# A change to a kernel

A Trainium2 kernel in raw Bass. Each change is traced through the code before it is run; then its result is given, and at the end why.

## The inputs

From the reference program:

~~~python
D_MODEL = 1024
BATCH = 1
SEQ = 512
DEPTH = 1
DEC_BATCH = 8
DEC_SEQ = 4
PAST_LEN = 2048
PAGE_SIZE = 128
SSD_HEADS = 8
SSD_HEAD_DIM = 64
SSD_INNER = SSD_HEADS * SSD_HEAD_DIM
SSD_GROUPS = 2
SSD_STATE = 128
SSD_CONV = 4
SSD_CHUNK = 128
CONV_DIM = SSD_INNER + 2 * SSD_GROUPS * SSD_STATE
ATT_HEADS = 8
ATT_HEAD_DIM = 64
ATT_INNER = ATT_HEADS * ATT_HEAD_DIM
IDX_HEADS = 8
IDX_DIM = 64
TOPK_MAX = 256
Q_BLOCK = 128
N_BUCKETS = 32
MAX_DISTANCE = 128
MEM_TOKENS = 256
MEM_HEADS = 4
MEM_HEAD_DIM = 128
MEM_INNER = MEM_HEADS * MEM_HEAD_DIM
PEER_HEADS = 8
PEER_KEYS = 128
PEER_EXPERTS = PEER_KEYS * PEER_KEYS
PEER_HALF = 128
PEER_QDIM = 2 * PEER_HALF
PEER_TOPK = 16
PEER_BLOCK = 128
MIX_WIDTH = SSD_INNER + ATT_INNER
IN_SPLITS = (SSD_INNER, CONV_DIM, SSD_HEADS, ATT_INNER, ATT_INNER, ATT_INNER, IDX_HEADS * IDX_DIM, IDX_DIM, IDX_HEADS)
IN_COLS = sum(IN_SPLITS)
ALPHA = (2.0 * DEPTH) ** 0.25
BETA = (8.0 * DEPTH) ** -0.25
LN_EPS = 1e-5
~~~

The reference program's inputs, by name, type and shape:

~~~text
x_prompt: float32 [1, 512, 1024]
mem_prompt: float32 [1, 256, 1024]
x_sample: float32 [8, 4, 1024]
cache_k: float32 [161, 128, 8, 64]
cache_v: float32 [161, 128, 8, 64]
cache_kidx: float32 [161, 128, 64]
cache_mem_k: float32 [8, 256, 4, 128]
cache_mem_v: float32 [8, 256, 4, 128]
state_ssm: float32 [8, 8, 64, 128]
state_conv: float32 [8, 3, 1024]
page_table: int32 [8, 16]
w_in: float32 [1024, 3664]
conv_w: float32 [4, 1024]
conv_b: float32 [1024]
dt_bias: float32 [8]
a_log: float32 [8]
d_skip: float32 [8]
ssd_norm_w: float32 [512]
rel_bias: float32 [32, 8]
w_out: float32 [1024, 1024]
ln1_g: float32 [1024]
ln1_b: float32 [1024]
w_cq: float32 [1024, 512]
w_ck: float32 [1024, 512]
w_cv: float32 [1024, 512]
w_co: float32 [512, 1024]
ln2_g: float32 [1024]
ln2_b: float32 [1024]
peer_wq: float32 [1024, 2048]
peer_subkeys: float32 [8, 2, 128, 128]
peer_u: float32 [16384, 1024]
peer_v: float32 [16384, 1024]
ln3_g: float32 [1024]
ln3_b: float32 [1024]
~~~

## The kernel

This version passes the check below. Parts that the changes do not touch are left out, as marked.

~~~python
import itertools
from contextlib import ExitStack
import numpy as np
import concourse.bass as bass
from concourse import mybir
F32 = mybir.dt.float32
F32R = mybir.dt.float32r
I32 = mybir.dt.int32
U32 = mybir.dt.uint32
ALU = mybir.AluOpType
ACT = mybir.ActivationFunctionType
AX_X = mybir.AxisListType.X
P = 128
D = 1024
KD = D // P
SEQ, NB, TS = 512, 8, 4
NS = NB * TS
NT = SEQ + NS
HALF = NT // 2
NTILE = SEQ // P + 1
STILE = NTILE - 1
H, HD = 8, 64
CONV = 1024
NPAGE, PAGE = 16, 128
PAST = NPAGE * PAGE
NKEY = PAST + NS
NBUCKET = 32
KV_RING, KV_STEP = 12, 256
MH, MD, MEM = 4, 128, 256
# ... lines 30 to 38 left out
S_KI, S_DT, S_WI, NSMALL = 0, 64, 72, 80
# ... lines 40 to 44 left out
PART = 512 + NS
# ... lines 46 to 62 left out
    def __call__(self, ins, sem=None):
        sem = self.own if sem is None else sem
        self.count_up(ins, sem)
        self.eng.wait_ge(sem, self.count[id(sem)])
class Ctx:
    def __init__(self, nc, A):
        self.nc, self.A = nc, A
        self.stack, self.sems = ExitStack(), []
        self.psum = self.stack.enter_context(nc.psum_tensor("psum", [P, 8, 512], F32))
        self.bank = [self.psum[:, i] for i in range(8)]
    def pair(self, i):
        return self.psum[:, 2 * i:2 * i + 2, 0:HALF]
    def keep(self, stack, name, shape, side="left"):
        return stack.enter_context(self.nc.sbuf_tensor(name, shape, F32, side=side))
    def sem(self, name, software_dma=False):
        s = self.nc.alloc_semaphore(name)
        if not software_dma:
            self.sems.append(s)
        return s
# ... lines 82 to 104 left out
    V, nk, last = c.nc.vector, (t + 1) * P, min(256, SEQ // 4) // 8
# ... lines 106 to 119 left out
def load_unit(c, eng, n):
# ... lines 121 to 124 left out
    for j in range(pages):
        at = (g * (NB // 2) + b) * NPAGE + q * pages + j
        page = eng.value_load(c.ptab[0:1, at:at + 1], min_val=0, max_val=src.shape[0] - 1)
        eng.dma_start(kv_slot(c, n)[:, j * 512:(j + 1) * 512],
                      src[bass.ds(page, 1)].rearrange("a p n -> p (a n)")).then_inc(c.kv_in[n % KV_RING], 16)
# ... lines 130 to 132 left out
        half = slice(HD * (b % 2), HD * (b % 2) + HD)
# ... lines 134 to 136 left out
def stage_front(c):
    nc, A, bank = c.nc, c.A, c.bank
    RING = 3
    NROWS = (NB + 1) * (TS + 3)
    with ExitStack() as es:
        def sb(name, shape, dt=F32):
            return es.enter_context(nc.sbuf_tensor(name, shape, dt))
# ... lines 144 to 183 left out
        NKC, HB, HT = PAST // 512, NB // 2, H * TS
# ... lines 185 to 198 left out
        x_in = [c.sem(f"x_in{k}") for k in range(KD)]
# ... lines 200 to 226 left out
        at = {name: g for g, name in enumerate(slots)}
# ... lines 228 to 232 left out
        with nc.Block() as block:
            @block.sync
            def _(sp):
# ... lines 236 to 245 left out
                for k in range(KD):
                    sp.dma_start(xT[:, k], A["xT"][:, k]).then_inc(x_in[k], 16)
# ... lines 248 to 286 left out
                sp.wait_ge(ix["idx_mm"], 2 * (NKC + 1))
# ... lines 288 to 298 left out
                sp.wait_ge(c.ki_in, 16 * KIDX_SP * NPAGE)
                sp.wait_ge(s["store"], 32)
            @block.tensor
            def _(pe):
# ... lines 303 to 315 left out
                def small():
                    dst = [take(("small", q)) for q in range(2)]
                    pe.wait_ge(f["wsmall_in"], 16)
                    for k in range(KD):
                        pe.wait_ge(x_in[k], 16)
# ... lines 321 to 325 left out
                def small_rows():
                    dst = take(("smallrow",))
                    pe.wait_ge(f["emptied"], at[("small", 1)] + 1)
# ... lines 329 to 388 left out
                def turn(t):
# ... lines 390 to 395 left out
                    ins.then_inc(s["tr_mm"], 1)
# ... lines 397 to 443 left out
                def new_states():
# ... lines 445 to 448 left out
                    pe.wait_ge(s["xdd_ready"], NTILE)
# ... lines 450 to 469 left out
                def sample_index():
                    pe.wait_ge(ix["q_ready"], 1)
                    pe.wait_ge(c.ki_in, 16 * KIDX_SP * NPAGE)
                    pe.wait_ge(c.ki_in_pool, 16 * (NB - KIDX_SP) * NPAGE)
# ... lines 474 to 488 left out
                    pe.wait_ge(s["ynT_ev"], NTILE)
# ... lines 490 to 494 left out
                def sample_sums():
                    pe.wait_ge(ix["w_ready"], 1)
                    pe.wait_ge(ix["relu"], 2 * (NKC + 1))
# ... lines 498 to 576 left out
            def _(act):
# ... lines 578 to 663 left out
                def sample_past():
                    act.wait_ge(f["bias_st"], 16)
                    act.wait_ge(ix["sel_mm"], 1)
                    nc.scalar.activation(c.scores[:, 0:512], bank[4][:], ACT.Copy).then_inc(ix["past"], 1)
# ... lines 668 to 723 left out
                act.wait_ge(s["yn_ready"], NTILE)
# ... lines 725 to 743 left out
            def _(dve):
# ... lines 745 to 800 left out
                for t in range(NTILE):
# ... lines 802 to 806 left out
                    dve.wait_ge(s["tr_mm"], t + 1)
# ... lines 808 to 872 left out
                def accumulate(t):
                    nk, sc = (t + 1) * P, score[t]
                    link(V.tensor_scalar(wi, c.small[:, t, S_WI:S_WI + H], H ** -0.5, None, ALU.mult))
# ... lines 876 to 886 left out
                def sample_queries():
# ... lines 888 to 890 left out
                    for half in range(2):
                        for i in range(2):
                            lo = HD * i
                            src = (c.qiT[:, :, SEQ:NT] if i == half else c.swapped[:])[lo:lo + HD]
# ... lines 895 to 898 left out
                    link(V.tensor_tensor(wx, c.small[0:NS, STILE, S_WI:S_WI + H].unsqueeze(2)
                                         .to_broadcast([NS, H, TS]),
                                         t_sel[0:NS].unsqueeze(1).to_broadcast([NS, H, TS]), ALU.mult), ix["wx"])
                def sample_weights():
# ... lines 903 to 907 left out
                    link(V.memset(c.scores[:, 512:PART], NOT_CAUSAL))
                def sample_list():
                    dve.wait_ge(ix["sel_mm"], 1)
                    new = c.scores[P - NS:P, 512:PART]
# ... lines 912 to 914 left out
                    link(V.tensor_copy(c.left, c.scores[:, 0:PART]))
# ... lines 916 to 929 left out
            def _(pool):
# ... lines 931 to 944 left out
                pool.dma_start(A["kidx_p"].rearrange("(t p) n -> p t n", p=P),
                               c.small[:, 0:STILE, S_KI:S_KI + HD]).then_inc(store, 16)
                pool.dma_start(A["kidx_s"], c.small[0:NS, STILE, S_KI:S_KI + HD]).then_inc(store, 16)
                pool.wait_ge(c.pt_in, 16)
                pool.wait_ge(f["filled"], at[("z", 4)] + 1)
                load_kidx(c, pool, 2 * NPAGE, 4 * NPAGE, c.ki_in_pool)
# ... lines 951 to 953 left out
                load_kidx(c, pool, 4 * NPAGE, 6 * NPAGE, c.ki_in_pool)
# ... lines 955 to 957 left out
                for lo in (0, HD):
                    pool.dma_start(c.swapped[lo:lo + HD], c.qiT[HD - lo:P - lo, :, SEQ:NT]).then_inc(c.swap_in, 16)
                for j in range(5):
# ... lines 961 to 966 left out
                    if j == 0:
                        pool.wait_ge(ix["idx_mm"], 2 * (NKC + 1))
                        for n in range(5, KV_RING, 2):
# ... lines 970 to 979 left out
                pool.wait_ge(c.ki_in_pool, 16 * (NB - KIDX_SP) * NPAGE)
def stage_attention(c):
    nc, A, bank = c.nc, c.A, c.bank
    NTP = SEQ // P
    BW = 2 * P
    HT, HB = H * TS, NB // 2
    NKC = PAST // 512
    KS = KV_STEP
    NST = PAST // KS
    UP = KS // PAGE
    NP_NEW = NKC * 512
    stop_k = SAMPLE_K
    with ExitStack() as es:
        def sb(name, shape, dt=F32):
            return es.enter_context(nc.sbuf_tensor(name, shape, dt))
        T = sb("Tbias", [P, H, BW])
        L = sb("logits", [P, 2, SEQ])
        E = sb("probs", [P, 2, SEQ])
        PT = sb("probsT", [P, 2, NTP, P])
        mx, den, rden = sb("mx", [P, 2, H]), sb("den", [P, 2, H]), sb("rden", [P, H])
        o = sb("att", [P, 512])
        LS = sb("logitsS", [P, 2, NKEY])
        farb = sb("far_bias", [P, 1])
        scS, wk, vals = c.scores[:, 0:PART], c.left, c.vals
        mskS, eqS, preS = sb("mskS", [P, PART]), sb("eqS", [P, PART]), sb("prefixS", [P, PART])
        thr, Tb = sb("thr", [NS, 1]), sb("thr_all", [P, 1])
# ... lines 1006 to 1011 left out
        trow, oh, omask, tsum = (k_of[n] for n in ("t_rows", "bucket_keys", "out_mask", "t_sum"))
        same, earlier = k_of["same_token"], k_of["earlier_part"]
        relbS = sb("relbS", [TS * NBUCKET, H])
        RB = sb("RB", [TS * NBUCKET, HB, H, TS])
        Q = sb("Qblk", [P, 2, 4, HB, H, TS])
        PTS = sb("PTS", [P, NPAGE + 1, P])
        low5, ngm, denS, rdenS = sb("mxS", [P, 2, NKC + 1]), *(sb(n, [P, 2]) for n in ("ngm", "denS", "rdenS"))
        Om = sb("OmS", [P, 2, 512])
        spare = PTS[0:NS].rearrange("p k n -> p (k n)").rearrange("p (m n) -> p m n", n=P)
        vs, Ma, Mb = (spare[:, lo:hi].rearrange("p a n -> p (a n)").rearrange("p (i n) -> p i n", n=stop_k)
                      for lo, hi in ((0, 6), (6, 10), (10, 14)))
# ... lines 1023 to 1029 stand in the diff
        def slot(n):
            return kv_slot(c, n)
        def arrived(n):
            return c.kv_in[n % KV_RING], 16 * UP * (n // KV_RING + 1)
        def unit(kind, i, b):
            return (kind * 2 * NST + i) * HB + b
        def used(i):
            return (z["log_mm"], i + 1 + i // NST) if i < 2 * NST else (v_used, i - 2 * NST + 1)
        def load_units(eng, parity, first, end):
            for n in range(first + parity, end, 2):
                eng.wait_ge(*used((n - KV_RING) // HB))
                load_unit(c, eng, n)
        NU = 4 * NST * HB
        with nc.Block() as block:
            @block.sync
            def _(sp):
                sp.dma_start(packed[:], A["att_const"]).then_inc(z["c_in"], 16)
                sp.dma_start(relbS[:], A["rel_bias_rows"]).then_inc(z["c_in"], 16)
# ... lines 1048 to 1053 stand in the diff
            @block.tensor
            def _(pe):
                def qk(t, h):
                    n, half, nk = t * H + h, slice(HD * (h % 2), HD * (h % 2) + HD), (t + 1) * P
# ... lines 1058 to 1061 left out
                def attend(t, between):
                    def turn(h):
                        n = t * H + h
                        pe.wait_ge(s["exp"], n + 1)
                        if n >= 2:
                            pe.wait_ge(s["pt"], n - 1)
# ... lines 1068 to 1070 left out
                        ins.then_inc(s["tr_mm"], 1)
                    def pv(h):
                        pe.wait_ge(s["pt"], t * H + h + 1)
# ... lines 1074 to 1076 left out
                        ins.then_inc(s["pv_mm"], 1)
                    if t:
# ... lines 1079 to 1083 left out
                        pe.wait_ge(z["masked"], NKC + 1)
# ... lines 1085 to 1094 left out
                def turn_out(t):
                    pe.wait_ge(s["att"], t + 1)
                    pe.wait_ge(s["pt"], (t + 1) * H)
# ... lines 1098 to 1104 left out
                def k_step(i):
                    g, q = i // NST, i % NST
                    m = g * (NST + 1) + q
# ... lines 1108 to 1111 left out
                    near = q - (NST - 2)
# ... lines 1113 to 1117 left out
                    for k in range(4):
                        for b in range(HB):
                            kk = slot(unit(0, i, b)).rearrange("p (j k n) -> p k j n", j=UP, k=4)
# ... lines 1121 to 1124 left out
                    if q == NST - 1:
                        m += 1
                        pe.wait_ge(z["logit"], m - 1)
                        nc.tensor.matmul(bank[5 + m % 2][:, 0:NS], RB[:].rearrange("k b h t -> k (b h t)"),
                                         oh[:, 512:PART], start=True, stop=False)
                        for k in range(4):
                            ins = nc.tensor.matmul(bank[5 + m % 2][:, 0:NS],
                                                   Q[:, g, k].rearrange("p b h t -> p (b h t)"), c.kT[:, k, SEQ:NT],
# ... lines 1133 to 1139 left out
                def sample_masks(g):
                    pe.wait_ge(z["mask"], 1)
                    pe.wait_ge(z["logit"], (g + 1) * (NST + 1))
                    if g == 0:
                        pe.wait_ge(s["pt"], H)
                    else:
                        pe.wait_ge(z["pt"], 5)
                    for q in range(NKC + 1):
                        n, part = g * (NKC + 1) + q, min(q, NKC - 1)
                        if n >= 2:
                            pe.wait_ge(z["masked"], n - (q > 0))
                        w, at = (512, 0) if q < NKC else (NS, 512)
# ... lines 1152 to 1156 left out
                def sample_turn(g):
                    pe.wait_ge(z["exp"], g + 1)
                    pe.wait_ge(z["masked"], (g + 1) * (NKC + 1))
                    pe.wait_ge(z["logit"], 2 * (NST + 1))
                    for q in range(5):
                        if 5 * g + q >= 2:
                            pe.wait_ge(z["pt"], 5 * g + q - 1)
                        for k in range(4 * q, min(4 * q + 4, NPAGE + 1)):
                            m = P if k < NPAGE else NS
                            ins = nc.tensor.transpose(bank[5 + (5 * g + q) % 2][0:m, (k % 4) * P:(k % 4 + 1) * P],
                                                      LS[:, g, k * P:k * P + m], c.ident[:])
                        ins.then_inc(z["tr_mm"], 1)
                def v_step(i):
# ... lines 1170 to 1175 stand in the diff
                        for b in range(HB):
# ... lines 1177 to 1187 stand in the diff
                        ins = nc.tensor.matmul(bank[5 + 2 * g][:, k * HB * TS:(k + 1) * HB * TS], Om[:, g, k * P:(k + 1) * P], tsum[:],
                                               start=True, stop=True)
                    ins.then_inc(z["ot_mm"], 1)
                far_bias()
# ... lines 1192 to 1213 left out
                for i in range(12, 2 * NST):
# ... lines 1215 to 1217 left out
            def _(act):
                def attend(t, between={}):
                    nk = (t + 1) * P
                    def exp(h):
                        n = t * H + h
                        act.wait_ge(s["logit"], n + 1)
                        if n >= 2:
                            act.wait_ge(s["tr_mm"], n - 1)
                        nc.scalar.activation(E[:, h % 2, 0:nk], L[:, h % 2, 0:nk], ACT.Exp, scale=-1.0,
                                             bias=mx[:, t % 2, h:h + 1],
                                             accum_out=den[:, t % 2, h:h + 1]).then_inc(s["exp"], 1)
                    def spread(h):
                        n = t * H + h
                        act.wait_ge(s["tr_mm"], n + 1)
                        if n >= 2:
                            act.wait_ge(s["pv_mm"], n - 1)
                        nc.scalar.activation(PT[:, h % 2, 0:t + 1], bank[2 + h % 2][:, 0:nk].rearrange(
                            "p (k q) -> p k q", q=P), ACT.Copy).then_inc(s["pt"], 1)
                    if t >= 2:
                        act.wait_ge(s["att"], t - 1)
                    for pair in range(4):
                        exp(2 * pair)
                        exp(2 * pair + 1)
# ... lines 1241 to 1251 left out
                def logits(i):
                    g, q = i // NST, i % NST
                    m = g * (NST + 1) + q
                    act.wait_ge(z["log_mm"], m + 1)
                    dst = LS[:, g, q * KS:(q + 1) * KS]
                    if q < NST - 2:
# ... lines 1258 to 1261 left out
                    if q == NST - 1:
                        m += 1
                        act.wait_ge(z["log_mm"], m + 1)
                        nc.scalar.activation(LS[:, g, PAST:NKEY], bank[5 + m % 2][:, 0:NS],
                                             ACT.Copy).then_inc(z["logit"], 1)
                def sample_exp(g):
                    act.wait_ge(z["max"], g + 1)
                    nc.scalar.activation(LS[:, g], LS[:, g], ACT.Exp, scale=-1.0, bias=ngm[:, g:g + 1],
# ... lines 1270 to 1276 stand in the diff
                        if q < 4:
                            nc.scalar.activation(PTS[:, 4 * q:4 * q + 4],
                                                 bank[5 + n % 2][:].rearrange("p (k r) -> p k r", k=4),
                                                 ACT.Copy).then_inc(z["pt"], 1)
                        else:
                            nc.scalar.activation(PTS[0:NS, NPAGE], bank[5 + n % 2][0:NS, 0:P],
                                                 ACT.Copy).then_inc(z["pt"], 1)
                def sample_out(g):
                    act.wait_ge(z["ot_mm"], g + 1)
                    at = SEQ + HB * TS * g
                    nc.scalar.activation(c.mixedT[:, 4:8, at:at + HB * TS],
                                         bank[5 + 2 * g][:, 0:4 * HB * TS]
                                         .rearrange("p (k r) -> p k r", k=4), ACT.Copy).then_inc(z["ot"], 1)
# ... lines 1290 to 1307 left out
            def _(dve):
                V = nc.vector
                link = Link(dve, d_own)
                def sample_setup():
# ... lines 1312 to 1316 left out
                    for g in range(2):
                        at = SEQ + g * HB * TS
# ... lines 1319 to 1327 left out
                def last_rounds(first, end):
                    pick_rounds(c, link, c.sc_last[:], STILE - 1, first, end)
                def attend(t, after={}):
                    nk = (t + 1) * P
                    far = max(0, nk - BW)
                    for h in range(H):
                        n = t * H + h
                        dve.wait_ge(s["qk_mm"], n + 1)
                        if n >= 2:
                            dve.wait_ge(s["exp"], n - 1)
# ... lines 1338 to 1344 left out
                        link(V.tensor_tensor_reduce(out=by_tile(l[:, 0:nk]), in0=by_tile(l[:, 0:nk]),
                                                    in1=mask_of(c, t), scale=-1.0, scalar=3e38, op0=ALU.add,
                                                    op1=ALU.min, accum_out=mx[:, t % 2, h:h + 1]), s["logit"])
# ... lines 1348 to 1350 left out
                def scale_out(t):
                    dve.wait_ge(s["exp"], (t + 1) * H)
                    link(V.reciprocal(rden[:], den[:, t % 2]))
                    dve.wait_ge(s["pv_mm"], (t + 1) * H)
                    if t:
                        dve.wait_ge(s["attT_mm"], t)
                    link(V.tensor_tensor(o[:].rearrange("p (h d) -> p h d", h=H),
                                         bank[4][:].rearrange("p (h d) -> p h d", h=H),
                                         rden[:].unsqueeze(2).to_broadcast([P, H, HD]), ALU.mult), s["att"])
                def sample_threshold():
# ... lines 1361 to 1375 left out
                    for i, op in enumerate((ALU.is_gt, ALU.is_equal)):
# ... lines 1377 to 1379 left out
                    link(V.tensor_tensor_scan(preS[:], c.ones[:, 0:1].to_broadcast([P, PART]), eqS[:], 0.0,
# ... lines 1381 to 1388 left out
                def mask_logits(g):
                    for q in range(NKC + 1):
                        n = g * (NKC + 1) + q
                        dve.wait_ge(z["mask_mm"], n + 1)
                        w = 512 if q < NKC else NS
                        part = LS[:, g, q * 512:q * 512 + w]
                        link(V.tensor_tensor_reduce(out=part, in0=part, in1=bank[((7, 3), (6, 5))[g][q % 2]][:, 0:w], scale=-1.0,
                                                    scalar=3e38, op0=ALU.add, op1=ALU.min,
                                                    accum_out=low5[:, g, q:q + 1]), z["masked"])
                    link(V.tensor_reduce(ngm[:, g:g + 1], low5[:, g], AX_X, ALU.min), z["max"])
# ... lines 1399 to 1405 stand in the diff
                    sample_rounds(c, link, first, end)
                F = ROUNDS_IN_FRONT
                rounds(F, F + 2)
                sample_setup()
# ... lines 1410 to 1424 left out
def layer_norm(c, link, r, mv, n, gb, out, pre, sqrt_done, count, done):
    V = c.nc.vector
    for q in range(2):
        link(V.bn_stats(mv[0:n, 6 * q:6 * q + 6], r[0:n, q * 512:(q + 1) * 512]))
    link(V.bn_aggr(mv[0:n, 12:14], mv[0:n, 0:12]))
    link(V.tensor_scalar(mv[0:n, 14:15], mv[0:n, 13:14], EPS, None, ALU.add), pre)
    link.eng.wait_ge(sqrt_done, count)
# ... lines 1432 to 1437 stand in the diff
    nc, A, bank = c.nc, c.A, c.bank
    mkT, mv_ = c.mkT, c.mv
    last = NTILE - 1
    with ExitStack() as es:
        def sb(name, shape, dt=F32):
            return es.enter_context(nc.sbuf_tensor(name, shape, dt))
        w = c.G[:].rearrange("p (k n) -> p k n", k=KD)
        x = sb("x_rows", [P, 2, D])
        wcq = sb("w_cq", [P, KD, 512])
        wco = sb("w_co", [P, MH, D])
        mkS = w.rearrange("p b (h m) -> p b h m", h=MH)
        spare = c.mixedT[:].rearrange("p k n -> p (k n)")[:, 0:4 * D].rearrange("p (b m n) -> p b m n", b=4, m=2)
# ... lines 1450 to 1452 left out
        PS, oS, rdenS = sb("pT_sample", [P, 2, 2, P]), sb("o_sample", [P, 512]), sb("rden_sample", [P, 1])
# ... lines 1454 to 1459 left out
        mx, den, rden = sb("mx_m", [P, 2, MH]), sb("den_m", [P, 2, MH]), sb("rden_m", [P, MH])
        r1, r2 = sb("resid1", [P, D]), sb("resid2", [P, D])
        st1, st2 = sb("mv1", [P, 16]), sb("mv2", [P, 16])
        gb1, gb2 = sb("ln1", [P, 2, D]), sb("ln2", [P, 2, D])
        names = ("gb", "wcq", "wco", "mix", "res1", "pre1", "sqrt1", "h1", "q_mm", "q_ev", "qm", "log_mm", "max", "exp",
# ... lines 1465 to 1471 stand in the diff
            return bank[6 + h // 2][0:rows(i), (h % 2) * MEM:(h % 2 + 1) * MEM]
        with nc.Block() as block:
            @block.sync
            def _(sp):
# ... lines 1476 to 1483 stand in the diff
                rows_in(1)
                sp.dma_start(wco[:], A["w_co"]).then_inc(s["wco"], 16)
                sp.dma_start(msum[:], A["mem_sum"]).then_inc(s["sum_in"], 16)
                sp.dma_start(gb2[:], A["ln2"].to_broadcast([P, 2, D])).then_inc(s["gb"], 16)
                for i in range(2, NTILE):
                    sp.wait_ge(s["res1"], i - 1)
                    rows_in(i)
                sp.wait_ge(s["mix"], NTILE)
# ... lines 1492 to 1495 left out
                sp.wait_ge(s["q_mm"], NTILE)
                for b in range(4, NB):
                    sp.dma_start(mvS[b], A["cmv"][b].rearrange("(k p) n -> p k n", p=P)).then_inc(s["mv_rest"], 16)
                sp.wait_ge(s["log_mm"], NTILE)
# ... lines 1500 to 1502 left out
            def _(pe):
                used = itertools.count()
                def mix(i):
                    if i == 1:
                        pe.wait_ge(s["res1"], 1)
                    if i >= 2:
                        pe.wait_ge(s["q_ev"], i - 1)
# ... lines 1510 to 1520 stand in the diff
                                                   start=first, stop=end)
                    ins.then_inc(s["mix" if i < last else "mix_mm"], 1)
                def fold_mix():
# ... lines 1524 to 1527 left out
                def transpose_h(i, done):
# ... lines 1529 to 1535 left out
                    ins.then_inc(s["tr_mm"], 1)
                    return k0 + 1
                def queries(i, transposed):
# ... lines 1539 to 1544 left out
                    pe.wait_ge(s["res1"], min(i + 2, NTILE))
# ... lines 1546 to 1550 left out
                def queries_sample(transposed):
                    pe.wait_ge(s["tr"], transposed)
                    pe.wait_ge(s["q_ev"], last)
                    for k in range(KD):
                        ins = nc.tensor.matmul(bank[1][k % 4 * NS:(k % 4 + 1) * NS, :], c.hT[:, k, SEQ:NT], wcq[:, k],
# ... lines 1556 to 1562 left out
                def early_scores(j):
# ... lines 1564 to 1566 left out
                    else:
                        pe.wait_ge(s["res2"], NTILE)
# ... lines 1569 to 1571 left out
                def logits(i):
                    if i < last:
                        pe.wait_ge(s["q_ev"], i + 1)
                    if i:
                        pe.wait_ge(s["pt"], i)
# ... lines 1577 to 1598 left out
                def transpose_sample():
                    pe.wait_ge(s["exp"], NTILE)
# ... lines 1601 to 1604 left out
                def outs_sample():
                    pe.wait_ge(s["pt"], NTILE)
# ... lines 1607 to 1623 left out
                def outs(i):
                    n = rows(i)
                    pe.wait_ge(s["pt"], i + 1)
                    pe.wait_ge(s["res1"], min(i + 3, NTILE))
# ... lines 1628 to 1634 left out
                def back(i):
# ... lines 1636 to 1641 left out
                    for half in range(2):
                        for h in range(MH):
                            dst, first, end = (bank[2 + half], h == 0, h == MH - 1) if i < last else (
# ... lines 1645 to 1689 left out
            def _(act):
# ... lines 1691 to 1698 left out
                def store_hT(i):
                    n = rows(i)
                    act.wait_ge(s["tr_mm"], next(used))
# ... lines 1702 to 1712 left out
                def exps(i):
# ... lines 1714 to 1717 left out
                    if i == last:
                        nc.scalar.activation(Pm[:, i % 2, 0], bank[6][:, 0:MEM], ACT.Exp, bias=mx[:, i % 2, 0:1],
                                             scale=SCALE, accum_out=den[:, i % 2, 0:1]).then_inc(s["exp"], 1)
                        return
                    for h in range(MH):
                        if (i, h) == (last - 1, MH // 2):
                            act.wait_ge(s["q_mm"], NTILE)
# ... lines 1725 to 1728 left out
                    ins.then_inc(s["exp"], 1)
                def weights(i):
# ... lines 1731 to 1737 left out
                    ins.then_inc(s["pt"], 1)
# ... lines 1739 to 1750 left out
                def weights_sample():
                    act.wait_ge(s["zero"], 1)
                    act.wait_ge(s["trp_mm"], NTILE)
# ... lines 1754 to 1757 left out
                    ins.then_inc(s["pt"], 1)
                def outs_sample():
                    act.wait_ge(s["rden"], 1)
                    act.wait_ge(s["o_mm"], NTILE)
                    nc.scalar.activation(oS[:], bank[0][:], ACT.Copy, scale=rdenS[:, 0:1]).then_inc(s["oS"], 1)
# ... lines 1763 to 1805 left out
            def _(dve):
                V = nc.vector
                link = Link(dve, d_own)
                def norm1(i):
                    n = rows(i)
                    dve.wait_ge(x_in[i % 2], 16 * (i // 2 + 1))
# ... lines 1812 to 1834 left out
                def probs(i):
                    n, Pt = rows(i), Pm[:, i % 2]
                    dve.wait_ge(s["exp"], i + 1)
# ... lines 1838 to 1862 left out
                dve.wait_ge(s["log_mm"], NTILE)
                link(V.reduce_max(mx[:, last % 2, 0:1], bank[6][:, 0:MEM], AX_X))
                link(V.tensor_scalar(mx[:, last % 2, 0:1], mx[:, last % 2, 0:1], -SCALE, None, ALU.mult), s["max"])
                dve.wait_ge(s["exp"], NTILE)
# ... lines 1867 to 1920 left out
class RouteBuffers:
    def __init__(self, c, stack):
        def sb(name, shape, dt=F32):
            return stack.enter_context(c.nc.sbuf_tensor(name, shape, dt))
        self.v16, self.cand = sb("v16", [P, 2, TOPK]), sb("cand", [P, NCAND])
        self.first, self.second, self.sample = ((sb("i16_" + n, [P, k, 2, TOPK], U32), sb("gi_" + n, [P, k, TOPK], U32))
                                                for n, k in (("first", BATCH), ("second", BATCH), ("sample", 2)))
# ... lines 1928 to 1937 left out
def score_programs(c, room):
    nc, A, bank = c.nc, c.A, c.bank
# ... lines 1940 to 1970 left out
    def pe_scores(pe):
        def scores(j):
# ... lines 1973 to 1995 left out
    def act_scores(act):
        def scores(j):
# ... lines 1998 to 2020 left out
    def dve_scores(dve):
        V = nc.vector
        for k in range(KD):
            V.tensor_copy(hH[:, k], c.hT[:, k, P:SEQ]).then_inc(h_split, 1)
            dve.wait_ge(h_split, 2 * k + 1)
            V.tensor_tensor(hL[:, k], c.hT[:, k, P:SEQ], hH[:, k].bitcast(F32), ALU.subtract).then_inc(h_split, 1)
# ... lines 2027 to 2054 left out
TB = 32
# ... lines 2056 to 2097 left out
def stage_activate(c):
    nc, A, bank = c.nc, c.A, c.bank
    S, hH, hL = c.S, c.hH, c.hL
    with ExitStack() as es:
        def sb(name, shape, dt=F32):
            return es.enter_context(nc.sbuf_tensor(name, shape, dt))
# ... lines 2104 to 2111 left out
        G = c.G[:].rearrange("p (a j t) -> p a j t", a=2, t=TB)
# ... lines 2113 to 2125 left out
        def steps(columns, dot, tile_pre, gates_out, late_picks, tile_gates, slots_in, hots, unit, route, flush):
# ... lines 2127 to 2130 left out
            for p in range(STILE):
                for st in range(TSTEP):
                    nc_, nd = STEP_COLS[p][st], STEP_DOTS[p][st]
                    routed, gates, first = st == (0 if p else 5), st == (0 if p else 7), st == 0 and p > 0
# ... lines 2135 to 2419 left out
def stage_experts(c):
    nc, A, bank = c.nc, c.A, c.bank
    with ExitStack() as es:
        def sb(name, shape, dt=F32):
            return es.enter_context(nc.sbuf_tensor(name, shape, dt))
# ... lines 2425 to 2427 left out
        G, a = [c.G_group[0], G_rest[:]], [c.a_group[0], a_rest[:]]
# ... lines 2429 to 2455 left out
        with nc.Block() as block:
            @block.sync
            def _(sp):
# ... lines 2459 to 2462 left out
                def body(r, b):
# ... lines 2464 to 2476 left out
                    if r is None and b == 1:
                        sp.dma_start(gb[:], A["ln3"].to_broadcast([P, 2, D])).then_inc(fin["gb"], 16)
# ... lines 2479 to 2487 left out
                sp.wait_ge(fin["store"], 16 * NTILE)
# ... lines 2489 to 2547 left out
            def _(dve):
# ... lines 2549 to 2560 left out
                def product(r, b, j):
# ... lines 2562 to 2565 left out
                    V.tensor_tensor(wf[:, j % 2].rearrange("p (b t) -> p b t", b=NTB),
                                    a[p][:, j].rearrange("p (b t) -> p b t", b=NTB),
                                    G[p].rearrange("p (b j t) -> p b j t", b=NTB, j=GS)[:, :, j],
# ... lines 2569 to 2582 left out
                def body(r, b):
                    g, p = at(r, 2, b), b % 2
                    first = r is None and b == 0
                    for j in range(GS):
# ... lines 2587 to 2589 left out
                        elif not first:
                            split(r, b - 1, GS - 1)
                        if first and j == GS - 1:
                            gather_weights()
                        if j == (GS - 1 if first else 0):
# ... lines 2595 to 2597 left out
                        if not first:
                            add(r, b, j)
                    for s in range(0 if first else GS, GR):
# ... lines 2601 to 2614 left out
                for i, t in enumerate(FINAL):
# ... lines 2616 to 2634 left out
            def _(pe):
                pe.sem_inc(v_mm, GS)
                def products(n, j, t):
                    for q in range(2):
                        for m, (w, x) in enumerate(((wH, vH), (wL, vH), (wH, vL))):
# ... lines 2640 to 2669 left out
def build(nc, A, upto=99, dump=None):
    c = Ctx(nc, A)
    with c.stack, ExitStack() as right:
        c.ident = c.keep(c.stack, "ident", [P, P])
        c.iota = c.keep(c.stack, "iota", [P, P])
        c.tri = c.keep(c.stack, "tri", [P, P])
        c.low = c.keep(c.stack, "low", [P, P])
        c.lowneg = c.keep(c.stack, "lowneg", [P, P])
        c.ones = c.keep(c.stack, "ones", [P, P])
        c.triS = c.keep(c.stack, "triS", [NS, NS])
        c.lowS = c.keep(c.stack, "lowS", [NS, NS])
        c.lowSneg = c.keep(c.stack, "lowSneg", [NS, NS])
        c.onesS = c.keep(c.stack, "onesS", [NS, NS])
        c.bsel = c.keep(c.stack, "bsel", [NS, NB])
        c.bcol = c.keep(c.stack, "bcol", [P, NB, NS])
        c.vecs = c.keep(c.stack, "vecs", [P, NVEC])
        c.fold = c.keep(c.stack, "fold", [P, NS])
        c.const = {"ident": c.ident, "iota": c.iota, "tri": c.tri, "low": c.low, "lowneg": c.lowneg, "ones": c.ones, "triS": c.triS, "lowS": c.lowS, "lowSneg": c.lowSneg, "onesS": c.onesS, "bsel": c.bsel, "bcol": c.bcol}
# ... lines 2688 to 2693 stand in the diff
                c.qT = c.keep(att, "qT", [P, 4, NT])
                c.kqT = c.keep(att, "kqT", [P, 8, NT])
# ... lines 2696 to 2702 stand in the diff
                c.swapped = c.keep(att, "qi_swapped", [P, 4, NS])
                c.bias_rows = nc.dram_tensor("bias_rows", [P, H * 3 * P], F32, kind="Internal").ap()
                c.ptab = att.enter_context(nc.sbuf_tensor("ptab", [1, NB * NPAGE], I32))
                c.sc_last = c.keep(att, "scores_last", [P, SEQ])
                c.max8 = c.keep(att, "max8", [P, 8])
# ... lines 2708 to 2727 stand in the diff
        memory.close()
        c.res0, c.resS = c.keep(c.stack, "res_first", [P, 3, PH * TOPK]), c.keep(c.stack, "res_sample", [P, 3, 2 * TOPK])
        c.ids, c.dot = c.stack.enter_context(nc.sbuf_tensor("gather_ids", [P, NG, GR], U32)), c.keep(c.stack, "dots", [P, NG, GR])
        c.ids_ready, c.dot_done, c.h_rep = c.sem("ids_ready"), c.sem("dot_done"), c.sem("h_rep")
        if dump and upto <= 6:
            return dump(c)
        c.S = c.keep(c.stack, "S", [P, STILE - 1, 2 * PH * NKEYS])
        c.acts = c.keep(c.stack, "acts", [P, RA, ND])
        c.G_group, c.a_group = [c.S[:, 0, 0:GCOL]], [c.S[:, 1, 0:GCOL].rearrange("p (j t) -> p j t", j=GS)]
        c.v_raw = [c.S[:, 2, j * D:(j + 1) * D] for j in range(2)]
# ... lines 2738 to 2740 left out
        with ExitStack() as routed:
            c.route = RouteBuffers(c, routed)
            c.hH = routed.enter_context(nc.sbuf_tensor("hH", [P, KD, ND], F32R))
            c.hL = routed.enter_context(nc.sbuf_tensor("hL", [P, KD, ND], F32R))
            c.S0_last = c.hT[:].rearrange("p k n -> p (k n)")[:, KD * NT - 2 * NKEYS:KD * NT]
            c.ug = c.keep(routed, "u_gather", [P, RG, D])
            c.ug_in = [c.sem(f"ug_in{i}", True) for i in range(RG)]
            c.u = c.keep(routed, "u_raw", [P, RAW, KD, P])
            c.uH, c.uL = (routed.enter_context(nc.sbuf_tensor(n, [P, RU, KD, P], F32R)) for n in ("uH", "uL"))
            stage_activate(c)
        hTs.close()
        stage_experts(c)
def shape_constants():
# ... lines 2754 to 2780 left out
    near = np.arange(PAST - 512, PAST)
    k["bucket_keys"] = onehot(np.concatenate([PAST + t - near[None, :], t - (np.arange(NS) % TS)[None, :]], 1)
                              ).transpose(1, 0, 2).reshape(TS * NBUCKET, 512 + NS)
    k["t_rows"] = (np.arange(TS * NBUCKET)[:, None] // NBUCKET == np.arange(TS)[None, :]).astype(f)
    half = NB // 2
# ... lines 2786 to 2806 left out
def layouts(x):
# ... lines 2808 to 2810 left out
    w_in = x["w_in"]
    cut = lambda at, n: w_in[:, at:at + n]
    wt = np.concatenate([cut(OFF_XBC, CONV), cut(OFF_Q, 512), cut(OFF_K, 512), cut(OFF_QI, 512)], 1)
    xr = np.concatenate([x["x_prompt"].reshape(SEQ, D), x["x_sample"].reshape(NS, D)], 0)
    vec = {n: x[n].reshape(-1) for n in VEC if n != "bias_far"}
    vec["bias_far"] = x["rel_bias"][NBUCKET - 1]
    out = {
# ... lines 2818 to 2838 left out
        "w_out": chunks(x["w_out"]),
# ... lines 2840 to 2846 left out
        "u_rows": x["peer_u"].reshape(NKEYS, NKEYS, D).transpose(1, 0, 2),
        "v_rows": x["peer_v"].reshape(NKEYS, NKEYS, D).transpose(1, 0, 2),
# ... lines 2849 to 2862 left out
def kernel(**inputs):
# ... lines 2864 to 2866 left out
    arrays, A = {}, {}
    for name, a in layouts({k: np.asarray(v) for k, v in inputs.items()}).items():
        arrays[f"in_{name}"] = a
        A[name] = nc.dram_tensor(f"in_{name}", a.shape, mybir.dt.from_np(a.dtype), kind="ExternalInput").ap()
    for name, shape in OUTPUTS.items():
        A[name] = nc.dram_tensor(f"out_{name}", shape, F32, kind="ExternalOutput").ap()
    A["gates"] = nc.dram_tensor("gate_table", [NG, P, GCOL], F32, kind="Internal").ap()
# ... lines 2874 to 2877 left out
~~~

## The check

Each version is built for the chip and then run in the instruction-level simulator with its race detector on. The run must end, and the outputs must be finite and agree with the reference within bounds. A version can fail by a data race, a semaphore race, a deadlock, NaN or inf, wrong values, a read of memory that it has not written, or a refusal by the build. The simulator fills memory that was never written with NaN and refuses most reads of bytes that still belong to an earlier tile.

## Change 1, to the kernel above

~~~diff
--- before.py
+++ after.py
@@ -1023,7 +1023,7 @@
         names = ("T_in", "qk_mm", "logit", "exp", "tr_mm", "pt", "pv_mm", "att", "attT_mm", "attT")
         s = {n: c.sem("dsap_" + n) for n in names}
         names = ("c_in", "rb", "far_mm", "cnt", "lim_mm", "mask", "qblk", "log_mm", "logit", "mask_mm",
-                 "masked", "max", "exp", "tr_mm", "pt", "pv_mm", "om", "ot_mm", "ot")
+                 "masked", "max", "exp", "tr_mm", "pt", "om", "ot_mm", "ot")
         z = {n: c.sem("dsas_" + n) for n in names}
         v_used = c.sem("v_used")
         d_own = c.sem("att_dve")
@@ -1048,6 +1048,10 @@
                 skew = bass.AP(c.bias_rows.tensor, P - 1, [[H * 3 * P - 1, P], [3 * P, H], [1, BW]])
                 sp.dma_start(T[:], skew).then_inc(s["T_in"], 16)
                 load_units(sp, 0, KV_RING, NU)
+                for n, chunks_of in enumerate((W_FIRST, W_REST)):
+                    sp.wait_ge(v_used, 2 * NST - 1 + n)
+                    for k in chunks_of:
+                        sp.dma_start(c.kv_rest[:, k], A["w_out"][:, k]).then_inc(c.w_in[k], 16)
             @block.gpsimd
             def _(pool):
                 load_units(pool, 1, KV_RING, NU)
@@ -1170,6 +1174,8 @@
                     g, q = i // NST, i % NST
                     if q == 0:
                         pe.wait_ge(z["pt"], 5 * (g + 1))
+                    if q == NST - 1:
+                        nc.tensor.matmul(bank[7 - g][:], PTS[0:NS, NPAGE], c.v[0:NS, STILE], start=False, stop=False)
                     for b in range(HB):
                         pe.wait_ge(*arrived(unit(1, i, b)))
                     for j in range(UP):
@@ -1177,11 +1183,8 @@
                             ins = nc.tensor.matmul(bank[7 - g][b * HT:(b + 1) * HT, :],
                                                    PTS[:, q * UP + j, b * HT:(b + 1) * HT],
                                                    slot(unit(1, i, b))[:, j * 512:(j + 1) * 512],
-                                                   start=q == 0 and j == 0, stop=False)
+                                                   start=q == 0 and j == 0, stop=q == NST - 1 and j == UP - 1)
                     ins.then_inc(v_used, 1)
-                    if q == NST - 1:
-                        nc.tensor.matmul(bank[7 - g][:], PTS[0:NS, NPAGE], c.v[0:NS, STILE],
-                                         start=False, stop=True).then_inc(z["pv_mm"], 1)
                 def sample_out(g):
                     pe.wait_ge(z["om"], g + 1)
                     for k in range(4):
@@ -1270,7 +1273,7 @@
                                          accum_out=denS[:, g:g + 1]).then_inc(z["exp"], 1)
                 def sample_turn(g):
                     if g:
-                        act.wait_ge(z["pv_mm"], g)
+                        act.wait_ge(v_used, NST * g)
                     for q in range(5):
                         n = 5 * g + q
                         act.wait_ge(z["tr_mm"], n + 1)
@@ -1399,7 +1402,7 @@
                 def sample_out(g):
                     dve.wait_ge(z["exp"], g + 1)
                     link(V.reciprocal(rdenS[:, g:g + 1], denS[:, g:g + 1]))
-                    dve.wait_ge(z["pv_mm"], g + 1)
+                    dve.wait_ge(v_used, NST * (g + 1))
                     link(V.scalar_tensor_tensor(Om[:, g], bank[7 - g][:], rdenS[:, g:g + 1], omask,
                                                 ALU.mult, ALU.mult), z["om"])
                 def rounds(first, end):
@@ -1432,6 +1435,7 @@
     link(V.reciprocal(mv[0:n, 15:16], mv[0:n, 14:15]))
     link(V.scalar_tensor_tensor(r[0:n, :], r[0:n, :], mv[0:n, 12:13], gb[0:n, 0], ALU.subtract, ALU.mult))
     link(V.scalar_tensor_tensor(out[0:n, :], r[0:n, :], mv[0:n, 15:16], gb[0:n, 1], ALU.mult, ALU.add), done)
+W_FIRST, W_REST = range(4, 8), range(4)
 WQ_RING = 3
 EARLY_Q = 2
 def stage_mix_memory(c):
@@ -1465,7 +1469,7 @@
                  "prob", "trp_mm", "pt", "o_mm", "oT", "co_mm", "res2", "pre2", "sqrt2", "h2", "tr_mm", "tr", "mk_in",
                  "mv_in", "mv_rest", "sum_in", "zero", "rden", "oS", "fold_mm", "qrow", "qT", "mix_mm", "mix_part", "co_part_mm", "co_part")
         s = {n: c.sem("mm_" + n) for n in names}
-        x_in, w_in = [c.sem(f"x_rows_in{i}") for i in range(2)], [c.sem(f"w_out_in{k}") for k in range(KD)]
+        x_in, w_in = [c.sem(f"x_rows_in{i}") for i in range(2)], c.w_in
         d_own = c.sem("mm_dve")
         SCALE = MD ** -0.5
         def logit_bank(i, h):
@@ -1476,8 +1480,6 @@
                 def rows_in(i):
                     src = A["x_rows"][i * P:(i + 1) * P] if i < last else A["x_rows"][SEQ:NT]
                     sp.dma_start(x[0:rows(i), i % 2], src).then_inc(x_in[i % 2], 16)
-                for k in range(KD):
-                    sp.dma_start(w[:, k], A["w_out"][:, k]).then_inc(w_in[k], 16)
                 rows_in(0)
                 sp.dma_start(gb1[:], A["ln1"].to_broadcast([P, 2, D])).then_inc(s["gb"], 16)
                 sp.dma_start(wcq[:], A["w_cq"]).then_inc(s["wcq"], 16)
@@ -1510,11 +1512,11 @@
                     if i >= 3:
                         pe.wait_ge(s["oT"], i - 2)
                     for half in range(2):
-                        for k in range(KD):
+                        for at, k in enumerate((*W_FIRST, *W_REST) if i < last else range(KD)):
                             if i == 0 and half == 0:
                                 pe.wait_ge(w_in[k], 16)
                             if i < last:
-                                dst, first, end = bank[half], k == 0, k == KD - 1
+                                dst, first, end = bank[half], at == 0, at == KD - 1
                             else:
                                 dst, first, end = bank[half][k % 4 * NS:(k % 4 + 1) * NS], k < 4, k >= 4
                             ins = nc.tensor.matmul(dst, c.mixedT[:, k, cols(i)], w[:, k, half * 512:(half + 1) * 512],
@@ -2688,6 +2690,10 @@
         memory = ExitStack()
         c.stack.enter_context(memory)
         c.mkT, c.mv = c.keep(memory, "mkT", [P, MH, MEM]), c.keep(memory, "mv_rows", [P, 2, 512])
+        c.h = c.keep(right, "h", [P, NTILE, D], "right")
+        hTs = right.enter_context(ExitStack())
+        c.G = c.keep(hTs, "Gtile", [P, KD * D], "right")
+        c.w_in = [c.sem(f"w_out_in{k}", True) for k in range(KD)]
         with ExitStack() as mid:
             c.mixedT = c.keep(mid, "mixedT", [P, KD, NT])
             with ExitStack() as att:
@@ -2696,7 +2702,9 @@
                 c.kT, c.qiT = c.kqT[:, 0:4], c.kqT[:, 4:8]
                 c.kiT = c.keep(att, "kiT", [P, NT])
                 c.v = c.keep(att, "v", [P, NTILE, 512])
-                c.small = c.keep(att, "small", [P, NTILE, NSMALL])
+                states = c.h[:].rearrange("p i n -> p (i n)")
+                conv = KD * (SEQ + 3) + KD * (NB + 1) * (TS + 3)
+                c.room, c.small = states[:, 0:conv], states[:, conv:conv + NTILE * NSMALL].rearrange("p (t n) -> p t n", t=NTILE)
                 c.pt_in, c.ki_in = c.sem("page_table_in"), c.sem("ki_in")
                 c.ki_in_pool = c.sem("ki_in_pool", True)
                 c.swap_in, c.ki_twice = c.sem("qi_swap_in", True), c.sem("ki_twice", True)
@@ -2708,20 +2716,16 @@
                 c.scores = c.keep(att, "scores_sample", [P, 6 * P])
                 listed = c.qiT.rearrange("p k n -> p (k n)")
                 c.left, c.vals = listed[:, 0:PART], listed[:, PART:PART + SAMPLE_K]
-                c.room = c.keep(att, "room", [P, KD * (SEQ + 3) + KD * (NB + 1) * (TS + 3)])
-                c.kidx = c.keep(att, "kidx", [P, NB // 2, PAST], "right")
+                c.kidx = c.G[:].rearrange("p (r n) -> p r n", r=NB // 2)
                 c.kv_first = c.room[:, 0:4 * 1024].rearrange("p (s n) -> p s n", s=4)
-                c.kv_rest = c.kidx[:].rearrange("p r n -> p (r n)").rearrange("p (s n) -> p s n", s=KV_RING - 4)
+                c.kv_rest = c.G[:].rearrange("p (s n) -> p s n", s=KV_RING - 4)
                 c.kv_in = [c.sem(f"kv_in{i}", i % 2 == 1) for i in range(KV_RING)]
                 stage_front(c)
                 stage_attention(c)
             if dump and upto <= 4:
                 return dump(c)
             c.reset_semaphores()
-            c.h = c.keep(right, "h", [P, NTILE, D], "right")
-            hTs = right.enter_context(ExitStack())
             c.hT = c.keep(hTs, "hT", [P, KD, NT], "right")
-            c.G = c.keep(hTs, "Gtile", [P, KD * D], "right")
             c.wq = c.G[:, 0:WQ_RING * KD * P].rearrange("p (i k n) -> p i k n", i=WQ_RING, k=KD)
             c.wq_in = [c.sem(f"wq_in{i}") for i in range(WQ_RING)]
             stage_mix_memory(c)
~~~

### Trace

1. Hunks in order.
- a: `pv_mm` leaves the `z` names.
- b: SP, after `load_units`, waits `v_used` >= 15, loads `w_out` chunks 4..7 into `c.kv_rest[:, k]`, waits >= 16, loads chunks 0..3; increments `c.w_in[k]`.
- c, d: the new-token matmul into `bank[7 - g]` moves to the head of `v_step` at `q == NST - 1`; `stop` moves to the last page matmuls.
- e, f: ACT and DVE wait on `v_used` instead of `z["pv_mm"]`.
- g: `W_FIRST`, `W_REST`.
- h, i: `stage_mix_memory` takes `c.w_in` and drops its loads of `w`.
- j: `mix` runs k as 4..7, 0..3 for `i < last`.
- k: `c.h`, `c.G`, `c.w_in` (flag `True`) are created before the front stage.
- l, m: `c.room`, `c.small` become views of `c.h`; `c.kidx`, `c.kv_rest` views of `c.G`; `hT` is allocated after `G`.

2. Constants. NST = 2048/256 = 8, UP = 2, HB = 4, NU = 4·8·4 = 128. V step i uses units 64+4i+b and ends with `ins.then_inc(v_used, 1)`, so `v_used` = i+1 after step i and ends at 16. Waits 15 and 16 are reachable.

3. Can the new loads overwrite a slot still being read? The slot is n % 12. `kv_first` has 4 slots and `kv_rest` 8; the body of `kv_slot` is left out, and these shapes give slot s < 4 in `kv_first`, slot s >= 4 in `kv_rest[:, s-4]`.
- Step 15: units 124..127, slots 4..7, `kv_rest` 0..3.
- Step 14: units 120..123, slots 0..3, `kv_first`.
- Step 13: units 116..119, slots 8..11, `kv_rest` 4..7.
`W_FIRST` writes `kv_rest` 4..7 after `v_used` >= 15, that is after step 14; only step 13 (value 14) is needed. `W_REST` writes 0..3 after value 16, step 15. The Trainium skill, "TensorE: Matmul & The Clock Gate", states that matmuls start and end in program order, so an increment on the last one covers the earlier ones. Both groups of slots are free when written.

4. Write after write against the ring loads. The last ring DMAs into slots 8..11 (units 116..119) and 4..7 (124..127), from SP or Pool, are each awaited by `pe.wait_ge(*arrived(unit(1, i, b)))` before the step's matmuls. For unit 127: `kv_in[7]` >= 32·11 = 352, the full count of its 11 loads. The chain DMA, PE wait, `v_used`, SP wait orders them. No unit above 127 exists, so nothing overwrites `w_out` afterwards.

5. SP order. Its last ring load is unit 126, waiting `used(114 // 4 = 28)` = (`v_used`, 13). The new waits come after every load that steps 14 and 15 need from SP, so no cycle forms.

6. The moved matmul. At q = 7 it runs with `start=False` on all 128 partitions of `bank[7 - g]`. The page matmuls write 32 partitions each (HT = 32), b = 0..3, one quadrant each. By the Trainium skill, "PSUM — Partial Sum Buffer", a first matmul clears bits per bank and quadrant, any write sets them, and the last-matmul flag changes nothing on trn2. At q = 0, j = 0 each quadrant is started over 512 columns, so all bits are set at q = 7 and the matmul adds. No matmul of this group precedes it with `stop=True`. The page's warning concerns different row tiles; all of these operands start at partition 0. Its input `PTS[0:NS, NPAGE]` is the fifth `z["pt"]` increment, covered by `pe.wait_ge(z["pt"], 5 * (g + 1))` at q = 0. Only summation order changes.

7. Removed `pv_mm`. ACT `sample_turn(1)` rewrites `PTS` after `v_used` >= 8, the end of step 7, which now follows the moved matmul in PE order. DVE `sample_out(g)` reads `bank[7 - g]` after 8 and 16, the ends of steps 7 and 15. Had the matmul stayed last these waits would miss it; the move closes that. The printed uses of `z["pv_mm"]` are all replaced; `s["pv_mm"]` is a separate name.

8. Layout of `w`. `c.G` is [128, 8192]; `kv_rest[:, k]` is columns 1024k..1024k+1023, and `w = c.G[:].rearrange("p (k n) -> p k n", k=KD)` has the same `w[:, k]`. Both name the one tensor `Gtile`, so the read finds bytes written under that name. `kidx` as 4 × 2048 matches the old [P, 4, 2048].

9. Does `w_in` survive `c.reset_semaphores()`? `sem(name, True)` skips `self.sems.append(s)`. The reset body is left out; `self.sems` is the only printed list, and `w_in` is not on it. Each `w_in[k]` gets exactly one increment of 16 and is waited with `pe.wait_ge(w_in[k], 16)` at i = 0, half = 0, for all eight k. One DMA per semaphore, starting at 0, meets the DMA rule. The DMAs may be in flight across the block end; their destination outlives the stage, and the first reader waits. The later overwrites of `G` (`mkS` after `sp.wait_ge(s["mix"], NTILE)`) follow PE's reads, hence the loads.

10. `mix` flags. For i < 4, `at == 0` (k = 4) starts `bank[half]` and `at == 7` (k = 3) ends it; `mixedT[:, k]` and `w[:, k]` stay paired. For i = 4 the order is `range(KD)` and the flags still use k. The sum is the same.

11. Views of `c.h`. `h` has 5·1024 = 5120 columns. conv = 8·515 + 8·9·7 = 4120 + 504 = 4624; `small` takes 400 more, to 5024 <= 5120. `room` and `small` are disjoint, and `kv_first` (0..4095) stays inside `room`. `small` keeps shape [P, 5, 80]. `h` proper is written in `stage_mix_memory`, after the attention block and the reset; no DMA into `room` remains open, because slots 0..3 were last awaited at step 14. The stores `kidx_p`, `kidx_s` read `small` in the front stage on `store`; the wait on that semaphore is not identifiable in the printed lines.

12. Space. Front and attention lose `room` 18496 B, `small` 1600 B, `kidx` 32768 B = 52864 B, and gain `h` 20480 + `G` 32768 = 53248 B: 384 B more per partition. The total cannot be formed from the printed lines. In the mix stage the set is unchanged. `G` then `hT` both sit on `hTs` and close in reverse order above `h`. Semaphores: eight move, one goes.

13. No fault follows from the printed lines. The riskiest new access is the load into `kv_rest` 0..3 while step 15 reads slots 4..7, closed by `sp.wait_ge(v_used, 2 * NST - 1 + n)` at n = 1. Open points lie in unseen lines: the reset's handling of `w_in`, DMAs open at block end, and the 384 B of growth. The forecast is a pass.

Verdict before the run: it passes the check (chance of passing: 77 in 100).

### Result

The version passed the check.

## Why change 1 passed

A near version read memory that it had not written, or went out of bounds:

~~~text
RuntimeError: Attempt to read data for sbuf tensor Gtile (id: 88) accessed memory that's potentially conflicting with
  - w_out_first (line 76, 
~~~

From that version to this one (the hunks that bear on the fault; 4 others are left out):

~~~diff
--- before.py
+++ after.py
@@ -1030,5 +1027,4 @@
         z = {n: c.sem("dsas_" + n) for n in names}
         v_used = c.sem("v_used")
-        first_w = c.w_first[:].rearrange("p (k n) -> p k n", n=D)
         d_own = c.sem("att_dve")
         def slot(n):
@@ -1052,10 +1048,9 @@
                 skew = bass.AP(c.bias_rows.tensor, P - 1, [[H * 3 * P - 1, P], [3 * P, H], [1, BW]])
                 sp.dma_start(T[:], skew).then_inc(s["T_in"], 16)
-                for k in W_FIRST:
-                    sp.dma_start(first_w[:, k - W_FIRST[0]], A["w_out"][:, k]).then_inc(c.w_in[k], 16)
                 load_units(sp, 0, KV_RING, NU)
-                sp.wait_ge(v_used, 2 * NST)
-                for k in W_SECOND:
-                    sp.dma_start(c.kv_rest[:, k - W_SECOND[0]], A["w_out"][:, k]).then_inc(c.w_in[k], 16)
+                for n, chunks_of in enumerate((W_FIRST, W_REST)):
+                    sp.wait_ge(v_used, 2 * NST - 1 + n)
+                    for k in chunks_of:
+                        sp.dma_start(c.kv_rest[:, k], A["w_out"][:, k]).then_inc(c.w_in[k], 16)
             @block.gpsimd
             def _(pool):
@@ -1441,6 +1436,5 @@
     link(V.scalar_tensor_tensor(r[0:n, :], r[0:n, :], mv[0:n, 12:13], gb[0:n, 0], ALU.subtract, ALU.mult))
     link(V.scalar_tensor_tensor(out[0:n, :], r[0:n, :], mv[0:n, 15:16], gb[0:n, 1], ALU.mult, ALU.add), done)
-W_FIRST, W_SECOND = range(2, 5), range(5, 8)
-W_ORDER = (*W_FIRST, *W_SECOND, 0, 1)
+W_FIRST, W_REST = range(4, 8), range(4)
 WQ_RING = 3
 EARLY_Q = 2
@@ -1521,5 +1513,5 @@
                         pe.wait_ge(s["oT"], i - 2)
                     for half in range(2):
-                        for at, k in enumerate(W_ORDER if i < last else range(KD)):
+                        for at, k in enumerate((*W_FIRST, *W_REST) if i < last else range(KD)):
                             if i == 0 and half == 0:
                                 pe.wait_ge(w_in[k], 16)
@@ -2699,4 +2691,8 @@
         c.stack.enter_context(memory)
         c.mkT, c.mv = c.keep(memory, "mkT", [P, MH, MEM]), c.keep(memory, "mv_rows", [P, 2, 512])
+        c.h = c.keep(right, "h", [P, NTILE, D], "right")
+        hTs = right.enter_context(ExitStack())
+        c.G = c.keep(hTs, "Gtile", [P, KD * D], "right")
+        c.w_in = [c.sem(f"w_out_in{k}", True) for k in range(KD)]
         with ExitStack() as mid:
             c.mixedT = c.keep(mid, "mixedT", [P, KD, NT])
@@ -2719,19 +2717,13 @@
                 listed = c.qiT.rearrange("p k n -> p (k n)")
                 c.left, c.vals = listed[:, 0:PART], listed[:, PART:PART + SAMPLE_K]
-                c.room = c.keep(att, "room", [P, KD * (SEQ + 3) + KD * (NB + 1) * (TS + 3)])
-                c.kidx = c.keep(att, "kidx", [P, NB // 2, PAST], "right")
+                c.kidx = c.G[:].rearrange("p (r n) -> p r n", r=NB // 2)
                 c.kv_first = c.room[:, 0:4 * 1024].rearrange("p (s n) -> p s n", s=4)
-                c.kv_rest = c.kidx[:].rearrange("p r n -> p (r n)").rearrange("p (s n) -> p s n", s=KV_RING - 4)
+                c.kv_rest = c.G[:].rearrange("p (s n) -> p s n", s=KV_RING - 4)
                 c.kv_in = [c.sem(f"kv_in{i}", i % 2 == 1) for i in range(KV_RING)]
                 stage_front(c)
-                c.w_in = [c.sem(f"w_out_in{k}", True) for k in range(KD)]
-                c.w_first = c.keep(att, "w_out_first", [P, len(W_FIRST) * D], "right")
                 stage_attention(c)
             if dump and upto <= 4:
                 return dump(c)
             c.reset_semaphores()
-            c.h = c.keep(right, "h", [P, NTILE, D], "right")
-            hTs = right.enter_context(ExitStack())
-            c.G = c.keep(hTs, "Gtile", [P, KD * D], "right")
             c.hT = c.keep(hTs, "hT", [P, KD, NT], "right")
             c.wq = c.G[:, 0:WQ_RING * KD * P].rearrange("p (i k n) -> p i k n", i=WQ_RING, k=KD)
~~~

The easiest place to break was the hand-over of `w_out`, which is written in `stage_attention` and read in `stage_mix_memory`. The deciding rule is the simulator's, stated in the check and seen in the message: it refuses a read of bytes that still belong to an earlier tensor.

In the passing version, `c.G = c.keep(hTs, "Gtile", [P, KD * D], "right")` stands before the front stage and outlives attention. The load target `c.kv_rest = c.G[:].rearrange(...)` and the reader's `w = c.G[:].rearrange(...)` are therefore one tensor with the same 1024-column chunks. The wait `sp.wait_ge(v_used, 2 * NST - 1 + n)` (15, then 16) keeps the loads off ring slots still being read.

The near version loaded chunks 2..4 into `w_out_first` on the `att` stack and chunks 5..7 into `kv_rest`, then a view of `kidx`. It allocated `Gtile` only after both were freed and relied on the addresses coinciding. `W_ORDER` begins at k = 2, a chunk that was loaded into `w_out_first`, and the message reports a read of `Gtile` refused for a conflict with that tensor.

If the right side fills downward, the addresses match. Chunk 2 of `Gtile` starts 53248 − 8192 = 45056 B below the top, and `w_out_first` starts 32768 + 12288 = 45056 B below it. On a chip that aliasing could deliver the right bytes (not run).

The trace in hindsight. Step 8 decided it: the writer `kv_rest[:, k]` and the reader `w[:, k]` are both `Gtile`, which is what the near version lacked. Steps 3 and 4 closed the ring overlap.

Step 13 named the `w_out` load into `kv_rest` 0..3 as the riskiest access, while the near run failed on ownership of the bytes.

Several steps rested on left-out lines:
- Step 3: the slot map of `kv_slot`.
- Step 9: the reset body and the `mkS` loads.
- Step 11: the first write of `h` and the wait on `store`.

For the build and the simulator, the pass settles that the 384 B fit, that the `w_in` waits are met after the reset, and that DMAs open at block end are accepted. None of it was run on a chip.

To carry over. When a load is hoisted into an earlier stage, check that its destination is a view of the tensor the later stage reads and that this tensor is allocated across both stages. Then check that the load waits for the last reader of the bytes it reuses.
